# A change to a kernel

A Trainium2 kernel in Tile. Each change is traced through the code before it is run; then its result is given, and at the end why.

## The inputs

From the reference program:

~~~python
D_MODEL = 1024
BATCH = 1
SEQ = 512
DEPTH = 1
GRID_W = 64
CTX_LEN = 256
EPS = 1e-6
N_MOD = 6
SGU_WIDTH = 1024
SGU_CHUNK = 128
SGU_GROUPS = 8
SGU_GROUP_DIM = SGU_WIDTH // SGU_GROUPS
GLA_HEADS = 4
GLA_KEY_DIM = D_MODEL // 2
GLA_VAL_DIM = D_MODEL
GLA_HEAD_K = GLA_KEY_DIM // GLA_HEADS
GLA_HEAD_V = GLA_VAL_DIM // GLA_HEADS
GLA_RANK = 16
GLA_GATE_NORMALIZER = 16.0
GLA_CHUNK = 64
D_FF = 2816
CONV_K = 3
IN_SPLITS = (SGU_WIDTH, SGU_WIDTH, GLA_KEY_DIM, GLA_VAL_DIM, D_MODEL, D_MODEL, GLA_KEY_DIM, GLA_VAL_DIM, 2 * GLA_RANK)
D_IN = sum(IN_SPLITS)
OFF_KVG = sum(IN_SPLITS[:6])
kernel_name = "hybrid_sgu_gla_convglu_prefix_dit"
_drawn_inputs = setup_inputs
def setup_inputs(seed: int = 0) -> dict:
    key = jax.random.key(seed)
    ks = jax.random.split(key, 32)
    def nrm(k, shape, scale):
        return jax.random.normal(k, shape, jnp.float32) * scale
    def gain(k, shape):
        return 1.0 + nrm(k, shape, 0.1)
    D = D_MODEL
    return {
        "x": nrm(ks[0], (BATCH, SEQ, D), 1.0),
        "c": nrm(ks[1], (BATCH, D), 1.0),
        "ctx": nrm(ks[2], (BATCH, CTX_LEN, D), 1.0),
        "c_ctx": nrm(ks[3], (D,), 1.0),
        "w_ada": nrm(ks[4], (DEPTH, D, N_MOD * D), 0.5 * D ** -0.5),
        "b_ada": nrm(ks[5], (DEPTH, N_MOD * D), 0.01),
        "norm1_g": gain(ks[6], (DEPTH, D)),
        "norm2_g": gain(ks[7], (DEPTH, D)),
        "w_in": nrm(ks[8], (DEPTH, D, D_IN), D ** -0.5),
        "sgu_ln_g": gain(ks[9], (DEPTH, SGU_WIDTH)),
        "sgu_ln_b": nrm(ks[10], (DEPTH, SGU_WIDTH), 0.01),
        "sgu_w": nrm(ks[11], (DEPTH, SGU_GROUPS, SGU_CHUNK, SGU_CHUNK), 0.5 * SGU_CHUNK ** -0.5),
        "sgu_b": gain(ks[12], (DEPTH, SGU_GROUPS, SGU_CHUNK)),
        "gla_w2": nrm(ks[13], (DEPTH, 2, GLA_RANK, GLA_KEY_DIM), GLA_RANK ** -0.5),
        "gla_b2": nrm(ks[14], (DEPTH, 2, GLA_KEY_DIM), 0.1),
        "gla_norm_g": gain(ks[15], (DEPTH, GLA_VAL_DIM)),
        "w_br_a": nrm(ks[16], (DEPTH, SGU_WIDTH, D), SGU_WIDTH ** -0.5),
        "w_br_b": nrm(ks[17], (DEPTH, GLA_VAL_DIM, D), GLA_VAL_DIM ** -0.5),
        "w_o": nrm(ks[18], (DEPTH, D, D), D ** -0.5),
        "ffn_w_up": nrm(ks[19], (DEPTH, D, 2 * D_FF), D ** -0.5),
        "ffn_conv_w": nrm(ks[20], (DEPTH, CONV_K, CONV_K, D_FF), 1.0 / CONV_K),
        "ffn_conv_b": nrm(ks[21], (DEPTH, D_FF), 0.01),
        "ffn_w_down": nrm(ks[22], (DEPTH, D_FF, D), D_FF ** -0.5),
        "final_norm_g": gain(ks[23], (D,)),
    }
def setup_inputs(seed=0):
    import zlib
    import numpy as np
    out = dict(_drawn_inputs(seed))
    spreads = {}
    factors = {'ctx': 4.032,
     'c_ctx': 6.136,
     'b_ada': 5.034,
     'sgu_ln_g': 8.0,
     'sgu_ln_b': 64.0,
     'sgu_b': 4.652,
     'gla_w2': 2.708,
     'gla_b2': 8.0,
     'gla_norm_g': 5.028,
     'ffn_conv_b': 31.983}
    for name, (base, spread) in spreads.items():
        noise = np.random.default_rng([zlib.crc32(name.encode()), seed]).standard_normal(out[name].shape)
        drawn = base * np.exp(spread * noise) if base else spread * noise
        out[name] = __import__('jax').numpy.asarray(drawn.astype(out[name].dtype))
    for name, factor in factors.items():
        out[name] = (out[name] * factor).astype(out[name].dtype)
    return out
~~~

## The kernel

This version passes the check below. Parts that the changes do not touch are left out, as marked.

~~~python
from contextlib import ExitStack
import concourse.bass as bass
import concourse.tile as tile
from concourse import mybir
from concourse.masks import make_identity
from concourse._compat import with_exitstack
F32 = mybir.dt.float32
F32R = mybir.dt.float32r
BF16 = mybir.dt.bfloat16
U32 = mybir.dt.uint32
AF = mybir.ActivationFunctionType
ALU = mybir.AluOpType
AX = mybir.AxisListType
P = 128
D = 1024
S = 512
LC = 256
KT = 8
# ... lines 19 to 21 left out
GW = 64
# ... lines 23 to 26 left out
AHEAD = 3
# ... lines 28 to 34 left out
):
    nc = tc.nc
    V, A, G, T = nc.vector, nc.scalar, nc.gpsimd, nc.tensor
    cp = stack.enter_context(tc.tile_pool(name="cp", bufs=1))
    wp = stack.enter_context(tc.tile_pool(name="wp", bufs=5))
# ... lines 40 to 42 left out
    pm = stack.enter_context(tc.tile_pool(name="pm", bufs=4, space=bass.MemoryType.PSUM))
    pg = stack.enter_context(tc.tile_pool(name="pg", bufs=4, space=bass.MemoryType.PSUM))
    cnt = [0]
    def nm(s):
        cnt[0] += 1
        return f"{s}_{cnt[0]}"
    def heap(shape, dt=F32, s="h"):
        return hp.tile(shape, dt, tag="h", name=nm(s))
    def late(shape, dt=F32, s="l"):
        return lp.tile(shape, dt, tag="l", name=nm(s))
    def small(n, s="s"):
        return sp.tile([P, n], F32, tag=f"sm{n}", name=nm(s))
    def mm():
        return pm.tile([P, 512], F32, tag="mm", name=nm("mm"))
    def gl():
        return pg.tile([P, 512], F32, tag="gl", name=nm("gl"))
# ... lines 59 to 61 left out
    def traced():
        return nc.cur_bb.bb.instructions
    def in_order(start, *engines):
        last = {}
        for i in traced()[start:]:
# ... lines 67 to 72 left out
    def behind(start, name):
        for i in traced()[start:]:
            tc.add_manual_dep(i, name, mybir.DependencyInfo(
                mybir.DependencyClass.NoSync, mybir.DependencyReason.DATA), reason="behind")
    def last_of(engine):
        return [i.name for i in traced() if i.engine == engine.engine][-1]
    def table_for(func):
        name = last_of(nc.scalar)
        start = len(traced())
        A.preload_act_table(func)
        behind(start, name)
    ident = const([P, P], "ident")
    make_identity(nc, ident)
# ... lines 86 to 108 left out
        tiles = []
# ... lines 110 to 114 left out
        return tiles
    START = len(traced())
    xin = tok_load(x[0], 4, heap)
    specs, loads, last_load = [], [], {}
    def raw_tile(kn, n):
        return wp.tile([P, kn, n], F32, tag="raw", name=nm("raw"), bufs=5)
    def split_new(raw, kn, n):
        wh = wp.tile([P, kn, n], F32R, tag="wh", name=nm("wh"))
        wl = wp.tile([P, kn, n], F32R, tag="wl", name=nm("wl"))
        A.copy(wh, raw)
        low = lambda: V.tensor_tensor(wl, raw, wh.bitcast(F32), op=ALU.subtract)
        if low_later:
            low_later[0].append(low)
        else:
# ... lines 129 to 159 stand in the diff
        raws = {}
        tt = [None, None]
        def load_raw(name, kh, nh, j):
            def load():
                raws[name, j] = raw_tile(2, 512)
                dma(raws[name, j], blk(kh, nh, j).rearrange("(k p) c -> p k c", p=P))
                last_load[name] = traced()[-1].name
            return load
        def add_rows(j, kh, nh):
            for kk in range(2):
                G.dma_start(tt[j][kk], blk(kh, nh, j)[kk * P:(kk + 1) * P, :], accum_op=ALU.add)
        def load_b12(j):
            def load():
                load_raw("b12", 0, 1, j)()
                if add_b12:
                    G.dma_start(raws["b12", j], blk(0, 0, j).rearrange("(k p) c -> p k c", p=P), accum_op=ALU.add)
            return load
        def load_t(j):
            def load():
                tt[j] = [pool([P, 512], s="tt") for _ in range(2)]
                start = len(traced())
# ... lines 181 to 187 stand in the diff
            wh = wp.tile([P, 2, 512], F32R, tag="wh", name=nm("wh"))
            wl = wp.tile([P, 2, 512], F32R, tag="wl", name=nm("wl"))
            for kk in range(2):
                A.copy(wh[:, kk, :], tt[j][kk])
                V.tensor_tensor(wl[:, kk, :], tt[j][kk], wh[:, kk, :].bitcast(F32), op=ALU.subtract)
            return wh, wl
        def split_raw(name, j):
            return lambda: split_new(raws.pop((name, j)), 2, 512)
        def split_t2(j):
            def split():
                r11, r12 = raws.pop(("b11k", j)), raws["b12", j]
                if not add_b12:
                    V.tensor_tensor(r12, r12, r11, op=ALU.add)
                for kk in range(2):
                    V.tensor_tensor(tt[j][kk], tt[j][kk], r11[:, kk, :], op=ALU.add)
                w = split_t(j)
                add_rows(j, 1, 0)
                return w
            return split
        def split_b11(j):
            def split():
                raws["b11k", j] = raws["b11", j]
                return split_new(raws.pop(("b11", j)), 2, 512)
            return split
# ... lines 212 to 214 left out
        if low_first:
            kept = {}
            def split_both(j):
                stream_load(base + 11 + j)
                kept[j] = split_raw("b21", j)()
                return split_t(j)
            t4 = [lambda j=j: split_both(j) for j in js]
            b21 = [lambda j=j: kept.pop(j) for j in js]
        specs.extend([split_b11(j) for j in js] + [(lambda j=j: split_t(j)) for j in js] + [split_t2(j) for j in js] +
                     (t1 + t4 + b21 if low_first else b21 + t1 + t4) + [split_raw("b22", j) for j in js])
        for o, fs in ((0, [load_raw("b11", 0, 0, j) for j in js]), (2, [load_t(j) for j in js]),
                      (4, [load_b12(j) for j in js]),
                      (10 if low_first else 6, [load_raw("b21", 1, 0, j) for j in js]),
                      (12 if low_first else 10, [load_raw("b22", 1, 1, j) for j in js])):
            loads.extend((base + o + j, fs[j]) for j in js)
    wi = w_in[0]
    for h in range(1, NH):
        if h > 1:
            w_cols(wi, O_V + h * 256, 256, 0, 4)
            w_cols(wi, O_V + h * 256, 256, 4, 4)
        for hh in ((1, 2), (3,), ())[h - 1]:
            w_cols(wi, O_K + hh * P)
            w_cols(wi, O_Q + hh * P)
    for j in range(KT):
        w_cols(wi, O_U + j * P)
    w_strassen(wi, O_VS, True, pool=late)
    w_strassen(wi, O_GA)
    for k in range(KT // 2):
        for hf in range(2):
# ... lines 244 to 250 stand in the diff
        w_cols(ffn_w_up[0], FF + f * P)
    splits = {}
    pos = [0, 0, 0]
    def stream_load(upto):
        while pos[0] < len(loads) and loads[pos[0]][0] < upto:
            loads[pos[0]][1]()
            pos[0] += 1
    def stream_split(upto):
        while pos[1] < min(upto, len(specs)):
            i = pos[1]
            stream_load(i + 1)
            splits[i] = specs[i]()
            pos[1] += 1
    def weights(lead=1, ahead=AHEAD):
        i = pos[2]
        pos[2] += 1
        stream_split(i + 1 + lead)
        stream_load(i + 1 + ahead)
        return splits.pop(i)
# ... lines 270 to 272 left out
    fv = [tuple(wp.tile([P, 2, 512], dt, tag=tag, name=nm(tag), **kw)
                for tag, dt, kw in (("raw", F32, dict(bufs=5)), ("wh", F32R, {}), ("wl", F32R, {})))
# ... lines 275 to 278 left out
    def ada_load(g):
# ... lines 280 to 282 left out
        for kp in range(KT // nk):
            for kind in range(2):
                t_ = (heap if g in (3, 4) else late)([P, nk, cg], s="wa")
                c0 = kind * D + G0[g] * P
                dma(t_, w_ada[0, kp * nk * P:(kp + 1) * nk * P, c0:c0 + cg].rearrange("(k p) c -> p k c", p=P))
                wa.append(t_)
        return wa
    def first_load(i):
        rows = lambda c0, n: wi[2 * i * P:(2 * i + 2) * P, c0:c0 + n].rearrange("(k p) c -> p k c", p=P)
        dma(fv[i][0], rows(O_V, 512))
        raw = heap([P, 2, 2, P], s="qkraw")
        for j, c0 in enumerate((O_Q, O_K)):
            dma(raw[:, j], rows(c0, P))
        fqk.append((raw, late([P, 2, 2, P], F32R, s="qkh"), late([P, 2, 2, P], F32R, s="qkl")))
# ... lines 297 to 313 left out
    for d in range(2):
        raw = late([96, 512], s="w2r")
        G.memset(raw, 0.0)
        for m in range(3):
            G.dma_start(raw[32 * m + 16 * d:32 * m + 16 * d + 16, :], gla_w2[0, d])
        w2r.append(raw)
    bg = []
    def tick(n=1):
        for _ in range(n):
            while bg:
# ... lines 324 to 326 left out
                except StopIteration:
                    bg.pop(0)
    def drain():
        while bg:
            tick()
    def split_act(src, n=512, s="a", lo_pool=heap, hi_pool=heap, eng=None):
        hi = hi_pool([P, n], F32R, s=s + "h")
        lo = lo_pool([P, n], F32R, s=s + "l")
        (eng or V.tensor_copy)(hi, src)
        V.tensor_tensor(lo, src, hi.bitcast(F32), op=ALU.subtract)
        return hi, lo
    def prod_k(ps, w, acts, k, c0, n):
        wh, wl = w
        ah, al = acts[k]
        for i, (a, b) in enumerate(((wh, ah), (wh, al), (wl, ah))):
            T.matmul(ps, a[:, k, :], b[:, c0:c0 + n], start=(k == 0 and i == 0), stop=(k == KT - 1 and i == 2))
    def prod_cm(ps, w, acts, c0=0, n=512):
        for k in range(KT):
            prod_k(ps, w, acts, k, c0, n)
    def prods_cm(pss, ws, acts, c0, n, then=None):
        for k in range(KT):
            ah, al = acts[k]
            steps = [(u, z) for u in range(len(ws)) for z in range(3)]
            if k == 0:
                steps.sort(key=lambda uz: uz[1])
            for u, z in steps:
                wh, wl = ws[u]
                a, b = ((wh, ah), (wl, ah), (wh, al))[z]
                T.matmul(pss[u], a[:, k, :], b[:, c0:c0 + n], start=(k == 0 and z == 0), stop=(k == KT - 1 and z == 2))
            if then:
                then(k)
    def prod_tm(ps, w2, acts, t):
        for k in range(KT):
            wh, wl = w2[k // 4]
            ah, al = acts[k]
            for i, (a, b) in enumerate(((ah, wh), (ah, wl), (al, wh))):
                T.matmul(ps, a[:, t * P:(t + 1) * P], b[:, k % 4, :], start=(k == 0 and i == 0),
                         stop=(k == KT - 1 and i == 2))
    def wide_step(ps, w, acts, t, k):
        wh, wl = w
# ... lines 367 to 397 stand in the diff
            ws = [weights(2, 5) for _ in range(2)]
            for kk in range(2):
                for hf in range(2):
                    for t in range(4):
                        wide_step(pss[hf][t], ws[hf], acts, t, 2 * k2 + kk)
                        if k2 == KT // 2 - 1 and kk:
                            done(hf, t, pss[hf][t])
                    step()
    def strassen(acts, done, step, low_first=False):
        def prod(ps, name, again):
            for j in range(2):
                wh, wl = weights(3, 6)
                for t in range(2):
                    for kk in range(2):
                        ah, al = acts(name, 2 * j + kk, t)
                        first = j == 0 and kk == 0 and not again
                        for i, (a, b) in enumerate(((ah, wh), (ah, wl), (al, wh))):
                            T.matmul(ps[t], a, b[:, kk, :], start=(first and i == 0),
                                     stop=(j == 1 and kk == 1 and i == 2), skip_group_check=again)
                step()
        pair = lambda pool: [pool() for _ in range(2)]
        a = pair(mm)
        prod(a, "a11", False)
        b = pair(gl)
        for t in range(2):
            A.copy(b[t], a[t])
        e = pair(mm)
        prod(e, "s3", False)
        es = [heap([P, 512], s="es") for _ in range(2)]
        for t in range(2):
            A.copy(es[t], e[t])
        prod(b, "s2", True)
        c = pair(gl)
        for t in range(2):
            A.copy(c[t], b[t])
            V.tensor_tensor(b[t], b[t], es[t], op=ALU.add)
        def c11():
            prod(a, "a12", True)
            for t in range(2):
                done(0, t, a[t], 1.0)
        if not low_first:
            c11()
        prod(c, "s1", True)
        for t in range(2):
            V.tensor_tensor(es[t], c[t], es[t], op=ALU.add)
            done(1, 2 + t, es[t], -1.0)
        prod(b, "a22", True)
        for t in range(2):
            done(0, 2 + t, b[t], 1.0)
        if low_first:
            c11()
        prod(c, "s4", True)
        for t in range(2):
            done(1, t, c[t], -1.0)
    def rstd_of(ss, n, dim):
        r = small(n, "rstd")
        A.activation(r, ss, AF.Sqrt, bias=eps_t, scale=1.0 / dim)
        V.reciprocal(r, r)
        return r
    def columns(rows, n, name, bank=mm):
        ps = bank()
        T.transpose(ps[:, :n], rows, ident[:n, :n])
# ... lines 460 to 465 left out
    A.activation(sg, cT, AF.Exp, scale=-1.0)
    V.tensor_scalar(sg, sg, 1.0, None, op0=ALU.add)
# ... lines 468 to 470 left out
    V.tensor_tensor(cs[:, :, 0], cT[:, 0:8], sg[:, 0:8], op=ALU.mult)
    V.tensor_tensor(cs[:, :, 1], cT[:, 8:16], sg[:, 8:16], op=ALU.mult)
# ... lines 473 to 475 left out
    for i in range(4):
        V.tensor_tensor(selm[:, i:i + 1], ident[:, 32 * (i // 2) + i % 2:32 * (i // 2) + i % 2 + 1],
                        ident[:, 64 + 32 * (i // 2) + i % 2:64 + 32 * (i // 2) + i % 2 + 1], op=ALU.add)
# ... lines 479 to 481 left out
    V.tensor_tensor(sel96[:, 0, :], ident[:, 0:32], ident[:, 32:64], op=ALU.add)
    for i in (64, 96):
        V.tensor_tensor(sel96[:, 0, :], sel96[:, 0, :], ident[:, i:i + 32], op=ALU.add)
# ... lines 485 to 487 left out
        A.activation(junk, pair[hf], AF.Square, accum_out=ss[:, hf:hf + 1])
    def rstd_a(ss):
        s1, v, r = small(1, "ss1"), small(1, "v"), small(1, "r")
# ... lines 491 to 493 left out
        A.activation(r, r, AF.Exp, scale=-0.5)
# ... lines 495 to 497 left out
        V.tensor_tensor(t_, r, r, op=ALU.mult)
        V.scalar_tensor_tensor(t_, t_, -0.5, v, op0=ALU.mult, op1=ALU.mult)
        V.scalar_tensor_tensor(r, t_, 1.5, r, op0=ALU.add, op1=ALU.mult)
    def norm_scale(pair, r, split=False):
        V.tensor_scalar(pair[0], pair[0], r, None, op0=ALU.mult)
# ... lines 503 to 506 left out
    def norm_tiles(tiles, then):
        n = len(tiles)
        ss = [small(2, "ss") for _ in range(n)]
        todo = [(t, hf) for t in range(n) for hf in range(2)]
# ... lines 511 to 541 left out
        for raw, wh, _ in (fqk[i], fv[i]):
            A.copy(wh, raw)
    def first_low(i):
        for raw, wh, wl in (fqk[i], fv[i]):
# ... lines 546 to 558 left out
    def ada_sel(g, asb):
        ng = GROUPS[g]
        k0 = G0[g]
# ... lines 562 to 569 left out
    def ada_mod(g):
        k0 = G0[g]
# ... lines 572 to 582 left out
        ps = gl()
        for kk in range(2):
# ... lines 585 to 589 left out
    def ctx_mod(k2, ps):
        f = heap([P, 2, LC], s="hcf")
        hi = heap([P, 2, LC], F32R, s="hch")
        lo = heap([P, 2, LC], F32R, s="hcl")
        for kk in range(2):
            k = 2 * k2 + kk
            A.activation(f[:, kk, :], ps[:, kk * 256:(kk + 1) * 256], AF.Identity, bias=bm_[:, k, 1:2],
                         scale=am[:, k, 1:2])
# ... lines 598 to 600 left out
        V.tensor_tensor(lo, f, hi.bitcast(F32), op=ALU.subtract)
# ... lines 602 to 609 left out
        ps = gl()
# ... lines 611 to 614 left out
    def first_step(i, k, z):
        ah, al = hx[k]
        _, wh, wl = (fqk if i < 2 else fv)[k // 2]
# ... lines 618 to 622 left out
        T.matmul(fps[i], a, b, start=(k == 0 and z == 0), stop=(k == KT - 1 and z == 2))
# ... lines 624 to 633 left out
    def v_out(t, ps):
        dst = [[z[:, t % 2, :] for z in (heads[h]["vx"][t // 2] if t < 4 else heads[h]["vc"])] for h in range(2)]
# ... lines 636 to 641 left out
        V.tensor_tensor(lo, ps, hi.bitcast(F32), op=ALU.subtract)
# ... lines 643 to 649 left out
        for raw in w2r:
# ... lines 651 to 672 left out
    for k in range(KT):
# ... lines 674 to 684 left out
        for z in range(3):
            if nxt and z == AT[g]:
                dst, aps = ada_dot(nxt)
# ... lines 688 to 712 left out
    pos[2] = 1
# ... lines 714 to 725 left out
    n2g, lng, lnb, gng, b2 = (vec_b[:, 8 * i:8 * i + 8] for i in range(5))
# ... lines 727 to 745 left out
        lm = wp.tile([P, 4, LC], F32, tag="raw", name=nm("lm"), bufs=5)
# ... lines 747 to 755 left out
        A.activation(l, l, AF.Exp, scale=-1.0)
        A.activation(l, l, AF.Ln, bias=one_t)
# ... lines 758 to 867 left out
        V.tensor_tensor(pair[1], raw, pair[0].bitcast(F32), op=ALU.subtract)
    def step_s0(h):
        S_ = heads[h]
        S_["st"] = []
        for d in range(2):
# ... lines 873 to 879 left out
            raw = heap([P, 256], s="stt")
# ... lines 881 to 883 left out
    def step_u(h, n0, n1):
        S_ = heads[h]
        for n in range(n0, n1):
            for d in range(2):
# ... lines 888 to 891 left out
                raw = heap([P, 256], s="stt")
                V.tensor_tensor(raw, u[:, :256], S_["raw", d], op=ALU.add)
# ... lines 894 to 916 left out
    def ctx_k(h, part):
        ps = mm()
        for k in range(KT):
            wh, wl = part(k)
# ... lines 921 to 931 left out
        ps = mm()
# ... lines 933 to 940 left out
    def v_units(h):
        v_tiles(h)
        w2 = weights(), weights()
        for t in range(6):
            ps = mm()
            prod_tm(ps[:, :256], w2, hx if t < 4 else hc, t % 4)
            dst = heads[h]["vx"][t // 2] if t < 4 else heads[h]["vc"]
# ... lines 948 to 956 left out
    for t in range(2):
        ps = mm()
        for k in range(KT):
            wh, wl = fv[k // 2][1:]
# ... lines 961 to 993 left out
    def hx_sums():
        a11, a21, a12, a22 = ([[z[:, c:c + 256] for z in hx[k0 + k]] for k in range(4)]
                              for k0, c in ((0, 0), (0, 256), (4, 0), (4, 256)))
        sums["a11"], sums["a12"], sums["a22"] = a11, a12, a22
        f_ = lambda z: z.bitcast(F32)
        def s3_split(pair, s3):
            def go():
                A.copy(pair[0], s3)
                V.tensor_tensor(pair[1], s3, f_(pair[0]), op=ALU.subtract)
            return go
        s4_t = None
        for k in range(4):
            f1, f2 = heap([P, 512], s="hf"), heap([P, 512], s="hf")
            u, v = heap([P, 512], s="hu"), heap([P, 512], s="hv")
            s1, q, s3, s4 = u[:, :256], u[:, 256:], v[:, :256], v[:, 256:]
            V.tensor_tensor(f1, f_(hx[k][0]), f_(hx[k][1]), op=ALU.add)
            V.tensor_tensor(f2, f_(hx[4 + k][0]), f_(hx[4 + k][1]), op=ALU.add)
            V.tensor_tensor(s3, f1[:, :256], f1[:, 256:], op=ALU.subtract)
            V.tensor_tensor(s1, f2[:, 256:], f1[:, 256:], op=ALU.subtract)
            V.scalar_tensor_tensor(q, s1, -1.0, f1[:, :256], op0=ALU.mult, op1=ALU.subtract)
            V.scalar_tensor_tensor(s4, q, -1.0, f2[:, :256], op0=ALU.mult, op1=ALU.subtract)
# ... lines 1015 to 1020 left out
            A.copy(xh, u)
            V.tensor_tensor(xl, u, f_(xh), op=ALU.subtract)
            A.copy(h4, s4)
            V.tensor_tensor(l4, s4, f_(h4), op=ALU.subtract)
            s3_low.append(s3_split(a21[k], s3))
            sums["s1"].append((xh[:, :256], xl[:, :256]))
            sums["s2"].append((xh[:, 256:], xl[:, 256:]))
            sums["s3"].append(a21[k])
            sums["s4"].append((h4, l4))
# ... lines 1030 to 1033 left out
    def sgu_load():
# ... lines 1035 to 1040 left out
        crow.extend(late([110, P], s="crow") for _ in range(2))
# ... lines 1042 to 1044 left out
    def sgu_turn(i):
        ps = mm()
        for g in range(4):
            T.transpose(ps[:, g * P:(g + 1) * P], sw[i][:, g, :], ident)
        swT.append(late([P, 4, P], s="swT"))
        V.tensor_copy(swT[i], ps)
    def sgu_bias(i):
        ps = mm()
        T.matmul(ps, ones, swT[i], start=True, stop=True)
        for g in range(4):
            V.scalar_tensor_tensor(sgb[i][:, g, :], ps[:, g * P:(g + 1) * P],
                                   lnb[:, 4 * i + g:4 * i + g + 1], sgb[i][:, g, :], op0=ALU.mult, op1=ALU.add)
    def conv_cols(i):
        ps = mm()
        T.transpose(ps[:, :110], crow[i], ident[:110, :110])
        V.tensor_copy(ccol[:, i * 110:(i + 1) * 110], ps[:, :110])
    summing = hx_sums()
    slots = [0]
    def u_slot():
        slots[0] += 1
        n = slots[0]
# ... lines 1066 to 1073 left out
    for j in range(KT):
        w = weights()
        ps = (mm if j < 3 else gl)()
        for k in range(KT):
            prod_k(ps, w, hx, k, 0, S)
            if k == 3:
                u_slot()
        u_slot()
        ug.append(heap([P, S], s="ug"))
        start = len(traced())
        A.activation(ug[j], ps, AF.Gelu)
        behind(start, last_exp[0])
    for low in s3_low:
        low()
    vraw = [[None] * 4 for _ in range(2)]
    stats = const([P, 4, 2, 6], "stats")
    def vs_done(hf, t, src, sign):
        vraw[hf][t] = late([P, 512], s="vr")
        A.activation(vraw[hf][t], src, AF.Gelu, scale=sign)
# ... lines 1093 to 1099 stand in the diff
        acc = []
        for _, _, c0 in todo_:
            a_ = late([P, 512], s="acc")
            G.memset(a_, 0.0)
            dma(a_[0:1, :], b_ada[0:1, c0:c0 + 512])
            acc.append(a_)
        for k in range(KT):
            for a_, (_, _, c0) in zip(acc, todo_):
                w_ = late([P, 512], s="wa2")
                dma(w_, w_ada[0, k * P:(k + 1) * P, c0:c0 + 512])
                V.scalar_tensor_tensor(a_, w_, c_col[:, k:k + 1], a_, op0=ALU.mult, op1=ALU.add)
                yield
        parts = []
        for a_, (kind, _, _) in zip(acc, todo_):
            if kind in ("g1", "g2"):
                parts.append(split_act(a_, s="acc", eng=A.copy, lo_pool=late, hi_pool=late))
# ... lines 1116 to 1118 left out
        for part, (kind, j, _) in zip(parts, todo_):
            ps = ada_bank[0]()
            if kind in ("g1", "g2"):
                T.matmul(ps, ones_r, part[0], start=True, stop=False)
                T.matmul(ps, ones_r, part[1], start=False, stop=True)
                t_ = late([P, 512], s=kind)
                A.copy(t_, ps)
                bc_g[kind, j] = t_
            else:
                for b in range(4):
                    T.matmul(ps[:, 4 * b:4 * b + 4], part[:, b * P:(b + 1) * P], ones[:, :4], start=True, stop=True)
                if kind not in cols:
                    cols[kind] = const([P, 8], "col_" + kind)
                V.tensor_copy(cols[kind][:, j * 4:j * 4 + 4], ps[:, 0:16:4])
# ... lines 1133 to 1135 left out
    g1_work = bg.pop()
    def sc_tick(work=sc_work):
        name, start = last_of(V), len(traced())
        next(work, None)
        for i in traced()[start:]:
            if i.engine == V.engine:
                tc.add_manual_dep(i, name, mybir.DependencyInfo(
                    mybir.DependencyClass.NoSync, mybir.DependencyReason.DATA), reason="sc_tick")
                name = i.name
    of_sums = lambda name, k, t: [z[:, t * P:(t + 1) * P] for z in sums[name][k]]
    slots[0] = 0
    def vs_step():
        slots[0] += 1
        n = slots[0]
        for _ in range(2 if 3 < n < 7 else 1 if n in (3, 7) else 0):
            sc_tick()
# ... lines 1152 to 1155 left out
    strassen(of_sums, vs_done, vs_step)
# ... lines 1157 to 1160 left out
    V.tensor_scalar(var[:, 1:5, :], oss, 1.0 / 256, None, op0=ALU.mult)
    V.tensor_copy(var[:, 0, :], mv[:, :, 1])
    A.activation(var, var, AF.Sqrt, bias=eps_t, scale=1.0)
# ... lines 1164 to 1166 left out
    V.scalar_tensor_tensor(vnb, mv[:, :, 0], -1.0, vrs, op0=ALU.mult, op1=ALU.mult)
    def vs_norm(i):
        name, start = last_of(nc.scalar), len(traced())
        for t in (2 * (i % 2), 2 * (i % 2) + 1):
            v_ = vraw[i // 2][t]
            if i < 2:
                V.tensor_scalar(v_, v_, vrs[:, t:t + 1], vnb[:, t:t + 1], op0=ALU.mult, op1=ALU.add)
            else:
                A.activation(v_, v_, AF.Identity, bias=vnb[:, t:t + 1], scale=vrs[:, t:t + 1])
        behind(start, name)
    a_act = []
    def sgu_part(j):
        ps = mm()
        for t in range(4):
            T.matmul(ps[:, t * P:(t + 1) * P], vraw[j // 4][t][:, (j % 4) * P:(j % 4 + 1) * P],
                     swT[j // 4][:, j % 4, :], start=True, stop=True)
        V.scalar_tensor_tensor(ps.rearrange("p (t r) -> p t r", t=4), ps.rearrange("p (t r) -> p t r", t=4),
                               lng[:, j:j + 1], sgb[j // 4][:, j % 4, :].unsqueeze(1).to_broadcast([P, 4, P]),
                               op0=ALU.mult, op1=ALU.add)
        V.tensor_tensor(ug[j], ps, ug[j], op=ALU.mult)
    def a_split():
        a_act.append(split_act(ug[len(a_act)], s="a", eng=A.copy))
    br = [[None] * 2 for _ in range(4)]
    def ga_done(hf, t, src, sign):
        br[t][hf] = late([P, 512], s="br")
        A.activation(br[t][hf], src, AF.Sigmoid, scale=sign)
    slots[0] = 0
# ... lines 1194 to 1199 stand in the diff
            sgu_part(n)
        if n >= KT:
            a_split()
    strassen(of_sums, ga_done, ga_step)
    a_split()
    slots[0] = 0
    low_banks = []
    def br_a_done(hf, t, ps):
        V.tensor_tensor(br[t][hf], ps, br[t][hf], op=ALU.mult)
        if hf == 0:
            low_banks.append(traced()[-1].name)
    def br_a_step():
        slots[0] += 1
        if slots[0] % 2 and len(a_act) < KT:
            a_split()
        if slots[0] < 14:
            for _ in range(2):
                sc_tick(g1_work)
# ... lines 1218 to 1232 stand in the diff
                todo.pop(0)()
    gb = [[None] * 2 for _ in range(4)]
    def gb_done(hf, t, src, sign):
        gb[t][hf] = src if sign < 0 and t > 1 else heap([P, 512], s="sgb")
        A.activation(gb[t][hf], src, AF.Sigmoid, scale=sign)
    os_ = [[None] * 2 for _ in range(4)]
    scale_todo = [(t, hf) for hf in range(2) for t in (0, 1, 2, 3)]
    def o_scale():
        slots[0] += 1
        if scale_todo:
            t, hf = scale_todo.pop(0)
            os_[t][hf] = late([P, 512], s="os")
            for q in range(2):
                h = 2 * hf + q
                A.mul(os_[t][hf][:, q * 256:(q + 1) * 256], o_tok[h][t // 2][:, t % 2, :], ors[:, h, t:t + 1])
        if slots[0] < 13:
            sc_tick(g1_work)
        if slots[0] == 13:
            for _ in range(3):
                sc_tick(g1_work)
    slots[0] = 0
    start = len(traced())
    strassen(of_sums, gb_done, o_scale)
# ... lines 1256 to 1342 stand in the diff
    bm2 = cols["sh"]
    x1 = []
    def x1_load():
        start = len(traced())
        for t in range(4):
            row = []
            for hf in range(2):
                t_ = late([P, 512], s="x1")
                dma(t_, x[0, t * P:(t + 1) * P, hf * 512:(hf + 1) * 512])
                row.append(t_)
            x1.append(row)
        behind(start, last_load["b12"])
    ss2 = const([P, 4, 2], "ss2")
    h2 = [(heap([P, S], F32R, s="h2h"), heap([P, S], F32R, s="h2l")) for _ in range(KT)]
    def norm2_root(t):
        s_ = small(1, "n2s")
        V.reduce_sum(s_, ss2[:, t, :], axis=AX.X)
        return rstd_of(s_, 1, D)
    xs_t = {}
    def norm2_xs(ts, rs):
        for t in ts:
            xs_t[t] = [heap([P, 512], s="xs") for _ in range(2)]
        for hf in range(2):
            for t, r in zip(ts, rs):
                A.mul(xs_t[t][hf], x1[t][hf], r)
    def norm2_part(hf, k2):
        ps = gl()
        for kk in range(2):
            k = 2 * k2 + kk
            for tt in range(2):
                o = kk * 256 + tt * P
                T.transpose(ps[:, o:o + P], xs_t[2 * hf + tt][k // 4][:, (k % 4) * P:(k % 4 + 1) * P], ident)
        f = heap([P, 512], s="h2f")
        for kk in range(2):
            k = 2 * k2 + kk
# ... lines 1378 to 1380 left out
            if on_act:
                A.activation(hh, pk, AF.Identity, bias=bm2[:, k:k + 1], scale=am2[:, k:k + 1])
            A.activation(fk, pk, AF.Identity, bias=bm2[:, k:k + 1], scale=am2[:, k:k + 1])
            if not on_act:
                V.tensor_copy(hh, fk)
            V.tensor_tensor(hl, fk, hh.bitcast(F32), op=ALU.subtract)
    def wo_gate(hf, t, src):
        tmp = late([P, 512], s="yt")
        V.tensor_tensor(tmp, src, bc_g["g1", hf], op=ALU.mult)
        return tmp
    def wo_add(hf, t, tmp, sign):
        V.tensor_tensor(x1[t][hf], x1[t][hf], tmp, op=ALU.add if sign > 0 else ALU.subtract)
    def wo_sq(hf, t, tmp):
        A.activation(tmp, x1[t][hf], AF.Square, accum_out=ss2[:, t, hf:hf + 1])
    tmps, later = {}, []
    def wo_done(hf, t, src, sign):
        if hf and t < 2:
            tmps[hf, t] = wo_gate(hf, t, src)
# ... lines 1399 to 1403 left out
        tmp = wo_gate(hf, t, src)
        wo_add(hf, t, tmp, sign)
# ... lines 1406 to 1409 left out
        if hf == 0:
            norm2_xs((t,), (norm2_root(t),))
            if t == 3:
                order_from.append(len(traced()))
    order_from = []
    def low_norm():
        sq = [(0, 0), (0, 1), (1, 0), (1, 1)]
        root = []
        for k2 in range(4):
            norm2_part(1, k2)
            if k2 == 0:
                for t in range(2):
                    wo_add(1, t, tmps[1, t], -1.0)
            if k2:
                for hf, t in ([], sq[:2], sq[2:3], sq[3:])[k2]:
                    wo_sq(hf, t, tmps.pop((hf, t)))
        root = [norm2_root(t) for t in range(2)]
        norm2_xs((0, 1), root)
    count[0] = 0
    def wo_step():
        count[0] += 1
        if count[0] == 1:
            x1_load()
            table_for(AF.Sqrt)
        if count[0] == 14:
# ... lines 1435 to 1442 stand in the diff
        e, o = flat(gact[2 * p]), flat(gact[2 * p + 1])
        s = late([P, 2, 256], s="s12")
        if p % 2 == 0:
            s4.append(late([P, 2, 256], s="s4"))
        V.tensor_tensor(s[:, 0, :], o[:, 256:], e[:, 256:], op=ALU.subtract)
        V.tensor_tensor(s[:, 1, :], s[:, 0, :], e[:, :256], op=ALU.add)
        V.tensor_tensor(e[:, 256:], e[:, :256], e[:, 256:], op=ALU.subtract)
        V.tensor_tensor(s4[-1][:, p % 2, :], s[:, 1, :], o[:, :256], op=ALU.subtract)
        s12.append(s)
    def conv_steps(f, pa, pv, keep=False):
        wcol = lambda tap: ccol[:, tap * FT + f:tap * FT + f + 1]
        a_ = heap([P, 8, GW], s="ca")
        A.copy(a_, pa)
        acc = heap([P, 8, GW], s="cacc")
        A.activation(acc, pa, AF.Identity, bias=ccol[:, 198 + f:199 + f], scale=wcol(4))
        gact.append(acc)
        if keep:
            pv_ = heap([P, 512], s="pvc")
            A.copy(pv_, pv)
            pv = pv_
        yield
        for n_, tap in enumerate((0, 1, 2, 3, 5, 6, 7, 8)):
            dy, dx = tap // 3 - 1, tap % 3 - 1
            r0, r1 = max(0, -dy), 8 - max(0, dy)
            c0, c1 = max(0, -dx), GW - max(0, dx)
            o = acc[:, r0:r1, c0:c1]
            V.scalar_tensor_tensor(o, a_[:, r0 + dy:r1 + dy, c0 + dx:c1 + dx], wcol(tap), o, op0=ALU.mult, op1=ALU.add)
            if n_ % 2:
                yield
        A.activation(acc, acc, AF.Gelu)
        V.tensor_tensor(acc, acc, pv.rearrange("p (r w) -> p r w", w=GW), op=ALU.mult)
# ... lines 1474 to 1476 left out
        for _ in conv_steps(f, pa, pv):
            pass
    ws = [weights(0) for _ in range(4)]
    pss = [mm() for _ in range(4)]
    def high_norm(k):
        if k == 6:
            stream_split(pos[2] + 1)
            norm2_part(0, 0)
        if k == 7:
            for k2 in range(1, 4):
                norm2_part(0, k2)
    prods_cm([z[:, 256:] for z in pss], ws, h2, 256, 256, high_norm)
    for i in (0, 2):
        prods_cm([z[:, :256] for z in pss[i:i + 2]], ws[i:i + 2], h2, 0, 256)
    in_order(order_from[0], T.engine, A.engine, V.engine)
    conv_part(0, pss[0], pss[1])
    conv_part(1, pss[2], pss[3])
# ... lines 1494 to 1497 left out
    def d_raw(kind, p):
        if kind == "b22":
            t_ = heap([P, 512], s="b22")
            dma(t_, tokens(2 * p + 1)[:, 512:])
            G.dma_start(t_, tokens(2 * p)[:, 512:], accum_op=ALU.add)
        else:
            t_ = wp.tile([P, 2, 512], F32, tag="raw", name=nm("raw"), bufs=5)
            dma(t_, tokens(2 * p + (kind == "rb")).rearrange("p (a c) -> p a c", c=512))
        dq[kind, p] = t_
    for p in range(NP):
        dloads += [("ra", p), ("b22", p)]
# ... lines 1509 to 1514 left out
    def d_pair():
        return tuple(wp.tile([P, 2, 512], F32R, tag=tag, name=nm(tag)) for tag in ("wh", "wl"))
    def split_into(wh, wl, raw):
        A.copy(wh, raw)
        V.tensor_tensor(wl, raw, wh.bitcast(F32), op=ALU.subtract)
    t2, ops = {}, {}
    def x_prep(p):
        d_load(2 * p + 7)
        ra, b22 = dq.pop(("ra", p)), dq["b22", p]
# ... lines 1524 to 1527 left out
        e = split_act(flat(gact[2 * p]), s="e", eng=A.copy)
        s = split_act(s12[p].rearrange("p a c -> p (a c)"), s="s", eng=A.copy)
        V.tensor_tensor(t2[p], ra[:, 0, :], b22, op=ALU.add)
        ops["a11", p] = [z[:, :256] for z in e]
        ops["s3", p] = [z[:, 256:] for z in e]
# ... lines 1533 to 1535 left out
    def t_prep(kind, ps_):
        w = d_pair()
        for j, p in enumerate(ps_):
            src = dq.pop(("b22", p)) if kind == "t3" else t2[p]
# ... lines 1540 to 1562 left out
    def down(ps, act, t, w, j, first, last, c0=0, n=512, again=False):
# ... lines 1564 to 1606 left out
        V.tensor_tensor(xv, xv, tmp, op=ALU.subtract if hf else ALU.add)
# ... lines 1608 to 1610 left out
        A.activation(tmp, xv, AF.Square, accum_out=ss3[:, t, part:part + 1])
# ... lines 1612 to 1614 left out
        V.tensor_tensor(xg[t], x1[t][hf], fng[hf], op=ALU.mult)
# ... lines 1616 to 1629 left out
        V.scalar_tensor_tensor(x1[t][hf], x1[t][hf], root[t], fng[hf], op0=ALU.mult, op1=ALU.mult)
        dma(out[0, t * P:(t + 1) * P, hf * 512:(hf + 1) * 512], x1[t][hf])
    bank = {}
    for name, pool in (("p1", gl), ("p5", gl), ("p7", mm), ("p6", mm)):
        bank[name] = [pool() for _ in range(2)]
# ... lines 1635 to 1715 left out
    for n_, (c0, n) in enumerate(((0, 384), (384, 128))):
        ps = mm()
# ... lines 1718 to 1753 left out
~~~

## The check

Each version is built for the chip and then run in the instruction-level simulator with its race detector on. The run must end, and the outputs must be finite and agree with the reference within bounds. A version can fail by a data race, a semaphore race, a deadlock, NaN or inf, wrong values, a read of memory that it has not written, or a refusal by the build. The simulator fills memory that was never written with NaN and refuses most reads of bytes that still belong to an earlier tile. Tile gives a tile its slot at its first write; tiles of one tag take their slots in the order in which the code first writes them, while other ready work may be reordered; a deadlock over slots is found when the kernel is built.

## Change 1, to the kernel above

~~~diff
--- before.py
+++ after.py
@@ -129,31 +129,14 @@
             low()
         return wh, wl
     low_later = []
-    def w_cols(w, c0, n=P, k0=0, kn=KT, scaled=False):
+    def w_cols(w, c0, n=P, k0=0, kn=KT):
         ap = w[k0 * P:(k0 + kn) * P, c0:c0 + n].rearrange("(k p) c -> p k c", p=P)
         held = []
         def load():
             held.append(raw_tile(kn, n))
             dma(held[0], ap)
-            last_load["cols"] = traced()[-1].name
-        def split():
-            if not scaled:
-                return split_new(held.pop(), kn, n)
-            raw = held.pop()
-            wh = wp.tile([P, kn, n], F32R, tag="wh", name=nm("wh"))
-            wl = wp.tile([P, kn, n], F32R, tag="wl", name=nm("wl"))
-            for kk in range(kn):
-                g_ = gng[:, k0 + kk:k0 + kk + 1]
-                A.mul(wh[:, kk, :], raw[:, kk, :], g_)
-                V.scalar_tensor_tensor(wl[:, kk, :], raw[:, kk, :], g_, wh[:, kk, :].bitcast(F32), op0=ALU.mult,
-                                       op1=ALU.subtract)
-            return wh, wl
         loads.append((len(specs), load))
-        specs.append(split)
-    def w_wide(w, scaled=False):
-        for hf in range(2):
-            for k in range(KT // 2):
-                w_cols(w, hf * 512, 512, 2 * k, 2, scaled)
+        specs.append(lambda: split_new(held.pop(), kn, n))
     def w_strassen(w, c0, add_b12=False, low_first=False, pool=heap):
         base = len(specs)
         blk = lambda kh, nh, j: w[(4 * kh + 2 * j) * P:(4 * kh + 2 * j + 2) * P, c0 + nh * 512:c0 + nh * 512 + 512]
@@ -181,7 +164,7 @@
                 for kk in range(2):
                     dma(tt[j][kk], blk(1, 1, j)[kk * P:(kk + 1) * P, :])
                 if low_first:
-                    behind(start, last_load["cols"])
+                    behind(start, last_load["b22"])
                 add_rows(j, 0, 1)
             return load
         def split_t(j):
@@ -244,7 +227,7 @@
             w_cols(w_br_a[0], hf * 512, 512, 2 * k, 2)
     w_strassen(wi, O_GB)
     w_strassen(wi, O_R)
-    w_wide(w_br_b[0], scaled=True)
+    w_strassen(w_br_b[0], 0)
     w_strassen(w_o[0], 0, True, True, late)
     for f in range(FT):
         w_cols(ffn_w_up[0], f * P)
@@ -367,31 +350,6 @@
         ah, al = acts(k, t)
         for i, (a, b) in enumerate(((ah, wh), (ah, wl), (al, wh))):
             T.matmul(ps, a, b[:, k % 2, :], start=(k == 0 and i == 0), stop=(k == KT - 1 and i == 2))
-    def of_cols(acts):
-        return lambda k, t: [z[:, t * P:(t + 1) * P] for z in acts[k]]
-    def of_blocks(acts):
-        return lambda k, t: [z[:, (k % 4) * P:(k % 4 + 1) * P] for z in acts[t, k // 4]]
-    def wide_half(hf, pss, acts, done, step, lead=4, ahead=AHEAD):
-        for k2 in range(KT // 2):
-            w = weights(1, ahead)
-            for kk in range(2):
-                for t in range(4):
-                    wide_step(pss[t], w, acts, t, 2 * k2 + kk)
-                step()
-            if k2:
-                stream_split(pos[2] + min(k2 + 1, lead))
-        for t in range(4):
-            done(hf, t, pss[t])
-    def wide_tm(acts, done, step, order=(0, 1, 2, 3)):
-        wide_half(0, [mm() for _ in range(4)], acts, done, step)
-        ws = [weights() for _ in range(KT // 2)]
-        for t in order:
-            ps = (mm if t != order[0] else gl)()
-            for k in range(KT):
-                wide_step(ps, ws[k // 2], acts, t, k)
-            done(1, t, ps)
-            step()
-            step()
     def wide_all(acts, done, step):
         pss = [[pool() for _ in range(4)] for pool in (mm, gl)]
         for k2 in range(KT // 2):
@@ -1093,7 +1051,7 @@
         V.bn_stats(stats[:, t, hf, :], vraw[hf][t])
     bc_g = {}
     cols = {}
-    ada_bank = [gl]
+    ada_bank = [mm]
     def ada2(kinds):
         cs0 = {"g1": 2048, "sh": 3072, "sc": 4096, "g2": 5120}
         todo_ = [(kind, j, cs0[kind] + j * 512) for kind in kinds for j in range(2)]
@@ -1194,6 +1152,8 @@
     def ga_step():
         slots[0] += 1
         n = slots[0] - 6
+        for _ in range({1: 3, 2: 3, 4: 2, 5: 1, 6: 1}.get(slots[0], 0)):
+            sc_tick()
         if -3 <= n <= 0:
             vs_norm(n + 3)
         if 0 <= n < KT:
@@ -1218,15 +1178,53 @@
     wide_all(lambda k, t: [z[:, t * P:(t + 1) * P] for z in a_act[k]], br_a_done, br_a_step)
     a_act.clear()
     ug.clear()
-    ada_bank[0] = mm
     todo = []
-    def turn(src, dst, key, bank, lo_pool=heap):
+    ob, mg = {}, {}
+    def sums_turn(dst, name, u, src, scale=None):
+        f_ = lambda z: z.bitcast(F32)
+        kept = lambda n_: dst.pop(("raw", n_, u))
+        def split(n_, raw, c=1.0):
+            hi, lo = heap([P, 512], F32R, s="mh"), heap([P, 512], F32R, s="ml")
+            if c == 1.0:
+                A.copy(hi, raw)
+                V.tensor_tensor(lo, raw, f_(hi), op=ALU.subtract)
+            else:
+                A.mul(hi, raw, c)
+                V.scalar_tensor_tensor(lo, raw, c, f_(hi), op0=ALU.mult, op1=ALU.subtract)
+            dst[n_, u] = hi, lo
         def go():
-            ps = bank()
+            ps = mm()
             for kk in range(4):
                 T.transpose(ps[:, kk * P:(kk + 1) * P], src[:, kk * P:(kk + 1) * P], ident)
-            dst[key] = split_act(ps, s="tr", eng=A.copy, lo_pool=lo_pool)
+            raw = ps
+            if scale is not None or name in ("a11", "a22"):
+                raw = heap([P, 512], s="mf")
+                if scale is None:
+                    A.copy(raw, ps)
+                else:
+                    for kk in range(4):
+                        A.mul(raw[:, kk * P:(kk + 1) * P], ps[:, kk * P:(kk + 1) * P], scale[:, kk:kk + 1])
+            if name in ("a11", "a22"):
+                dst["raw", name, u] = raw
+                split(name, raw)
+            elif name == "a21":
+                q, d = kept("a11"), kept("a22")
+                s3 = heap([P, 512], s="ms")
+                V.tensor_tensor(s3, q, raw, op=ALU.subtract)
+                split("s3", s3)
+                V.tensor_tensor(d, d, raw, op=ALU.subtract)
+                V.tensor_tensor(q, q, d, op=ALU.add)
+                split("s2", q, -1.0)
+                split("s1", d)
+                dst["raw", "q", u] = q
+            else:
+                split("a12", raw)
+                q = kept("q")
+                V.tensor_tensor(q, q, raw, op=ALU.subtract)
+                split("s4", q)
         return go
+    def turn_names(hf, t):
+        return (("a11", "a21"), ("a12", "a22"))[hf][t // 2], t % 2
     def do(n=1):
         for _ in range(n):
             if todo:
@@ -1256,87 +1254,36 @@
     for i in [i for i in traced()[start:] if i.engine == V.engine][:12]:
         tc.add_manual_dep(i, low_banks[-1], mybir.DependencyInfo(
             mybir.DependencyClass.NoSync, mybir.DependencyReason.DATA), reason="low_banks")
-    ada_bank[0] = gl
-    ob = {}
     def r_done(hf, t, src, sign):
         sr = heap([P, 512], s="sr")
-        A.activation(sr, src, AF.Sigmoid, scale=sign)
-        V.tensor_tensor(sr, os_[t][hf], sr, op=ALU.mult)
-        if sign > 0:
-            V.tensor_tensor(sr, src, sr, op=ALU.mult)
-        else:
-            V.scalar_tensor_tensor(sr, src, sign, sr, op0=ALU.mult, op1=ALU.mult)
-        todo.append(turn(sr, ob, (t, hf), mm if hf == 0 and t < 2 or hf and t > 1 else gl))
+        A.activation(sr, src, AF.Silu, scale=sign)
+        V.tensor_tensor(os_[t][hf], os_[t][hf], sr, op=ALU.mult)
+        todo.append(sums_turn(ob, *turn_names(hf, t), os_[t][hf], gng[:, 4 * hf:4 * hf + 4]))
     count = [0]
+    turns = {10: 1, 11: 1, 12: 1, 13: 1, 14: 2}
     def r_step():
         count[0] += 1
-        if count[0] > 10:
-            do()
+        do(turns.get(count[0], 0))
     strassen(of_sums, r_done, r_step)
     hx.clear()
     sums.clear()
-    do(len(todo) - 2)
-    mg, mf = {}, {}
-    def mg_turn(t, hf):
-        s_, u, f_ = gb[t][hf], t % 2, lambda z: z.bitcast(F32)
-        def split(name, src, scale=1.0):
-            hi, lo = heap([P, 512], F32R, s="mh"), heap([P, 512], F32R, s="ml")
-            if scale == 1.0:
-                A.copy(hi, src)
-                V.tensor_tensor(lo, src, f_(hi), op=ALU.subtract)
-            else:
-                A.mul(hi, src, scale)
-                V.scalar_tensor_tensor(lo, src, scale, f_(hi), op0=ALU.mult, op1=ALU.subtract)
-            mg[name, u] = hi, lo
-        def go():
-            ps = gl()
-            for kk in range(4):
-                T.matmul(ps[:, kk * P:(kk + 1) * P], s_[:, kk * P:(kk + 1) * P], ident, is_transpose=True,
-                         start=kk == 0, stop=kk == 3, skip_group_check=True)
-            if t > 1 and hf == 0:
-                mf["a21", u] = heap([P, 512], s="mf")
-                A.copy(mf["a21", u], ps)
-            elif hf == 0:
-                mf["a11", u] = heap([P, 512], s="mf")
-                A.copy(mf["a11", u], ps)
-                split("a11", ps)
-                d = heap([P, 512], s="ms")
-                V.tensor_tensor(d, ps, mf["a21", u], op=ALU.subtract)
-                split("s3", d)
-            elif t > 1:
-                split("a22", ps)
-                d, q = mf.pop(("a21", u)), mf["a11", u]
-                V.tensor_tensor(d, ps, d, op=ALU.subtract)
-                V.tensor_tensor(q, q, d, op=ALU.add)
-                split("s2", q, -1.0)
-                split("s1", d)
-            else:
-                split("a12", ps)
-                q = mf.pop(("a11", u))
-                V.tensor_tensor(q, q, ps, op=ALU.subtract)
-                split("s4", q)
-        return go
-    def br_b_done(hf, t, ps):
+    def br_b_done(hf, t, src, sign):
         s_ = gb[t][hf]
-        V.tensor_tensor(s_, ps, s_, op=ALU.mult)
-        V.tensor_tensor(s_, s_, br[t][hf], op=ALU.add)
-        if hf:
-            todo.append(mg_turn(t, hf))
-        elif t > 1:
-            todo.extend([mg_turn(t, 0), mg_turn(t - 2, 0)])
+        V.tensor_tensor(s_, src, s_, op=ALU.mult)
+        if sign > 0:
+            V.tensor_tensor(s_, br[t][hf], s_, op=ALU.add)
+        else:
+            V.tensor_tensor(s_, br[t][hf], s_, op=ALU.subtract)
+        todo.append(sums_turn(mg, *turn_names(hf, t), s_))
     count[0] = 0
+    late_turns = {5: 2}
     def br_b_step():
         count[0] += 1
-        if count[0] > 1:
-            do()
-        if count[0] < 5:
-            for _ in range(2):
-                sc_tick()
-        if count[0] == 7:
-            for _ in range(3):
-                sc_tick()
-    wide_tm(of_blocks(ob), br_b_done, br_b_step, (2, 0, 3, 1))
-    drain()
+        do((turns if count[0] > 9 else late_turns).get(count[0], 0))
+    of_turned = lambda dst: lambda name, k, t: [z[:, k * P:(k + 1) * P] for z in dst[name, t]]
+    strassen(of_turned(ob), br_b_done, br_b_step)
+    ob.clear()
+    ada_bank[0] = gl
     am2 = const([P, 8], "am2")
     V.tensor_scalar(am2, cols["sc"], 1.0, None, op0=ALU.add)
     V.tensor_tensor(am2, am2, n2g, op=ALU.mult)
@@ -1435,8 +1382,8 @@
             low_later.append(later)
             stream_split(pos[2] + 4)
             low_later.clear()
-        do()
-    strassen(lambda name, k, t: [z[:, k * P:(k + 1) * P] for z in mg[name, t]], wo_done, wo_step, True)
+        do(late_turns.get(count[0], 0))
+    strassen(of_turned(mg), wo_done, wo_step, True)
     gact, s12, s4 = [], [], []
     flat = lambda z: z.rearrange("p r w -> p (r w)")
     def token_sums(p):
~~~

### Trace

1. The hunks in order.
 - `w_cols` loses `scaled` and the `last_load["cols"]` write; `w_wide` goes.
 - `load_t` with `low_first` orders behind `last_load["b22"]`.
 - `w_br_b` becomes `w_strassen(w_br_b[0], 0)` (tags raw, wh, wl; heap `tt`).
 - `of_cols`, `of_blocks`, `wide_half` and `wide_tm` go.
 - `ada_bank` starts as `mm` and turns `gl` only after branch b.
 - `ga_step` gains `sc_tick` calls.
 - `turn` and `mg_turn` become `sums_turn`, with `mm` banks and heap tiles.
 - `r_done` uses Silu; `r_step`, `br_b_step` and `wo_step` use turn tables; `drain()` goes.

2. Does the new order dependence name a load that exists? `load_raw` writes `last_load[name]` for "b22". A non-low_first matrix has 14 specs, with loads at base+0, 2, 4, 6 and 10. `w_o` has base+14, and its `load_t` sits at base+16. `loads` is consumed in list order, so the `w_br_b` b22 loads are traced first. The key exists. In the printed lines, the only reader of "cols" was the changed line.

3. Do the raw slots (5) survive `w_br_b` followed by `w_o`? `weights(3, 6)` at index i splits to i+4, then loads indices below i+7.
 - At i=0 raw holds b11×2, b12×2 and b21_0, which is five.
 - At i=1, `split_t2(0)` at index 4 is traced before the load of b21_1, so b11_0 is done.
 - At i=2 `split_t2(1)` finishes b11_1. At i=4 b22_0 loads, after both b21 splits.
 - At i=8 and i=9 the b11 tiles of `w_o` load. Beside them only b22×2 remain.
 - At i=12 and 13 the `w_o` b12 tiles load, by which time b22 (indices 12, 13) has been split.

 No more than five are live, so this closes.

4. Does the weight order match the products? Non-low specs run b11, t, t2, b21, t1, t4, b22. `strassen` without `low_first` runs a11, s3, s2, a12, s1, a22, s4. Seven pairs on each side, in the same order as for `O_R`. The definitions of t1 and t4 are left out, but they are generic in `w`.

5. Does each turn find its operands? `step()` runs 14 times. In `strassen`, `done` fires after step 8 for (0,0),(0,1); after 10 for (1,2),(1,3); after 12 for (0,2),(0,3); after 14 for (1,0),(1,1). `turn_names` gives a11, a11, a22, a22, a21, a21, a12, a12.
 - `turns`: step 10 runs a11/0, 11 a11/1, 12 a22/0, 13 a22/1, 14 both a21.
 - a21 pops `("raw","a11",u)` and `("raw","a22",u)`, both written, and leaves `("raw","q",u)`.
 - The two a12 turns wait in `todo`. `late_turns` runs them at step 5 of the next `strassen`; a12 is first read after step 6 and s4 later.
 - For `w_o`, `low_first` only moves a12 later. s3 and s2 exist since step 14 of branch b.

 All keys are written before they are read.

6. Are the sums the same as in `hx_sums`? There s3 = a11−a21, s1 = a22−a21, q = −(s1+a11), s4 = −q−a12. The new code has s3 = q−raw with q = a11, d = a22−a21, q = a11+d, `split("s2", q, -1.0)`, s1 = d, s4 = q−a12. Identical. `q` is changed in place only after s3 has read it and after the a11 split was traced, which Tile orders.

7. Signs and scale. In `r_done`, Silu of `sign * src` is the gate, multiplied into `os_`; the old path computed sigmoid(y)·y with the sign applied. Same value. The Trainium skill lists Silu among the activation functions and `out = func(scale * in + bias)`. In `br_b_done`, `br - src*gate` for sign −1 is right. Where `gb` aliases the old `es` tile it is a fresh heap tile from `O_GB`, and branch b allocates its own. The gain now multiplies the activations by `gng[:, 4*hf+kk]`. After the transpose the partition is feature kk·128+p of half hf, the same column the old weight scaling used per k row.

8. Operand legality: `V.tensor_tensor(s3, q, raw)` has one PSUM input at most, since q and d are heap tiles. The transposes write [128,512] fp32, one bank.

9. PSUM slots. A turn takes `mm`. In `strassen` mm holds a×2 and e×2; e is copied to `es` after step 4. At step 5 the two turns take e's banks, whose last reader is that copy. At steps 10–14 a's banks are also read out. The `sc_tick` matmuls come late in the generator (step 10 below), at GA steps 5 and 6, when e is free; `gl` is full with b and c, so `mm` is the right bank. `g1_work` reaches its matmuls only after the 32 (k, acc) yields if it has two kinds. `wide_all` spans 26 ticks, so its eight held banks are not asked for more there.

10. Does the sc generator still end? Ticks: vs 1+2+2+2+1 = 8, GA 3+3+2+1+1 = 10, total 18, plus any in left-out lines. The old total was 8+8+3 = 19 plus `drain()` on `bg`. If one kind is carried, the k loop takes 16 ticks, reached exactly at GA step 4, and steps 5 and 6 serve the two PE blocks. Whether a further yield lies in the left-out lines 1116–1118 decides if a nineteenth is needed; that cannot be read. The tick table lands on 16 and then two singles, which fits a generator of 18. What `bg` still held for `drain()` is likewise left out.

11. Heap and late totals cannot be formed because the pool sizes are left out. The ob set grows from 16 to 28 tiles, but it is spread over steps 10 to 14 and step 5, while hx and sums tiles of finished products free their slots; the eight `sr` tiles held for turning are now short-lived. `os_` lives slightly longer in late, while the sc accumulators end earlier.

12. Weighing: keys, signs, banks and weight order all close on printed lines. The riskiest new access is the read of `cols["sc"]` by `am2`, closed only as far as the 18 ticks suffice; next is heap room. Nothing printed leads to a failure, so a pass is forecast.

Verdict before the run: it passes the check (chance of passing: 66 in 100).

### Result

The version passed the check.

## Why change 1 passed

A near version deadlocked:

~~~text
DeadlockException: Deadlock detected!
Tile mm_1047_5098 (needed by I-5099, InstMatmult from kernel.py::1198) is waiting for a slot of tag 'mm' of pool 'pm' (bufs=4); all of that tag's slots are held by mm_1033_5022, mm_1034_5023, mm_1043_5073, mm_1044_5074.
Tile wh_1085_5291 (needed by I-5293, InstTensorCopy from kernel.py::124) is waiting for a slot of tag 'wh' of pool 'wp' (bufs=5); all of that tag's slots are held by wh_1053_5117, wh_1063_5156, wh_1073_5214, wh_1075_5236, wh_1078_5256.
[cut]
~~~

From that version to this one:

~~~diff
--- before.py
+++ after.py
@@ -1277,5 +1277,5 @@
         todo.append(sums_turn(mg, *turn_names(hf, t), s_))
     count[0] = 0
-    late_turns = {3: 1, 4: 1}
+    late_turns = {5: 2}
     def br_b_step():
         count[0] += 1
~~~

The weakest place is the four `mm` banks during a `strassen` that still owes two a12 turns. There `a = pair(mm)` and `e = pair(mm)` fill `bufs=4`. `a` stays held until its a12 product is done. `e` is freed by `A.copy(es[t], e[t])`, which is traced after step 4, once `prod(e, "s3", False)` has ended. With `late_turns = {5: 2}` both turns call `ps = mm()` after the first half of the s2 product, so they can take the two banks of `e`.

The near version had `{3: 1, 4: 1}`. Its turns ask for a fifth `mm` tile before those copies are traced; the step 3 turn even precedes the second half of s3. The message agrees: an InstMatmult waits for a slot of 'mm', held by `mm_1033_5022`, `mm_1034_5023`, `mm_1043_5073`, `mm_1044_5074`. By the hunk's line numbers `kernel.py::1198` is the `T.transpose` of a turn, and the holders are two pairs of adjacent names, as `a = pair(mm)` and `e = pair(mm)` give them. The 'wh' wait is likely a consequence, as splits pile up behind the stalled products. The deciding rule comes from the code and the message: four slots, and a slot returns only after its last accessor. Reordering does not let the copies go first: `es` and the tiles that the turn writes after its transposes share the heap tag, whose tiles are first written in code order, and the turn is traced before the copies. Whether the branch b or the `w_o` `strassen` stalled is not named. That build gave no program.

On a chip. No chip run of this version is shown, and a pass in the simulator leaves that open.

The trace in hindsight. Step 9 decided it: "e is copied to `es` after step 4. At step 5 the two turns take e's banks", which is the margin the near version loses.

One false reason stands in the same step: "`gl` is full with b and c" at GA steps 5 and 6. `c = pair(gl)` comes after `prod(b, "s2", True)`, so after step 6; at those steps `strassen` itself holds only the two `b` banks there.

Steps 10 and 11 rested on left-out lines: the length of the generator, what `bg` held, and the pool sizes. The pass settles that `cols["sc"]` was written in time and that heap and late had room. Recounted, the 18 ticks against 19 and the 28 tiles against 16 hold.

To carry over. When deferred work that takes a PSUM tile is moved into another product's steps, count the slots of its tag at that very step. Check that the copy freeing a slot is traced before the request.
